# A change to a kernel

A Trainium2 kernel in Tile for eight cores. Each change is traced through the code before it is run; then its result is given, and at the end why.

## The inputs

From the reference program:

~~~python
D_MODEL = 2048
BATCH = 1
SEQ = 256
DEPTH = 1
S5_WIDTH = D_MODEL // 2
S5_GROUP = 16
S5_GROUPS = S5_WIDTH // S5_GROUP
S5_STATE = 64
LRU_WIDTH = D_MODEL // 2
LRU_BLOCKS = 16
LRU_BLOCK = LRU_WIDTH // LRU_BLOCKS
CONV_WIDTH = 4
LRU_C = 8.0
HEAD_DIM = 128
N_HEADS = 8
ATTN_WIDTH = N_HEADS * HEAD_DIM
Q_BLOCK = 128
N_BRANCH = 3
D_FF = 4 * D_MODEL
IN_COLS = S5_WIDTH + LRU_WIDTH + 3 * ATTN_WIDTH + N_BRANCH * D_MODEL
EPS = 1e-6
kernel_name = "hybrid_s5_rglru_stickbreak_gated"
~~~

## The kernel

This version passes the check below.

~~~python
import contextlib
import itertools
import math
from concourse import mybir, bass
bf = mybir.dt.bfloat16
f32 = mybir.dt.float32
i32 = mybir.dt.int32
AX = ("core_a", "core_b", "hbm")
OP = mybir.AluOpType
AF = mybir.ActivationFunctionType
MAGIC = 12582912.0
TWO_PI = 2.0 * math.pi
def input_shard_spec():
    return {
        "s5_lam_re": (None, AX, None), "s5_lam_im": (None, AX, None), "s5_log_dt": (None, AX),
        "s5_b_re": (None, AX, None, None), "s5_b_im": (None, AX, None, None),
        "s5_c_re": (None, AX, None, None), "s5_c_im": (None, AX, None, None),
        "s5_d": (None, AX), "s5_w_glu": (None, None, AX), "s5_b_glu": (None, AX),
        "lru_conv_w": (None, None, AX), "lru_conv_b": (None, AX),
        "lru_w_r": (None, AX, None, None), "lru_b_r": (None, AX, None),
        "lru_w_i": (None, AX, None, None), "lru_b_i": (None, AX, None), "lru_lambda": (None, AX),
        "w_br_s5": (None, None, AX), "w_br_lru": (None, None, AX), "w_br_attn": (None, None, AX),
        "w_out": (None, None, AX), "norm_mlp_g": (None, AX),
        "w_up": (None, None, AX), "w_down": (None, AX, None),
    }
def kernel(tc, ins, outs):
    nc = tc.nc
    out = outs[0]
    with contextlib.ExitStack() as st:
        pool = st.enter_context(tc.sbuf_pool(name="sb", bufs=1))
        pp = st.enter_context(tc.psum_pool(name="ps", bufs=1))
        wpool = st.enter_context(tc.sbuf_pool(name="wp", bufs=1))
        es = contextlib.ExitStack()
        early = es.enter_context(tc.sbuf_pool(name="early", bufs=1))
        prs = contextlib.ExitStack()
        prep = prs.enter_context(tc.sbuf_pool(name="prep", bufs=1))
        late = None
        def G(shape, dt, name):
            return pool.tile(shape, dt, name=name)
        def P(shape, dt, name, bufs=1):
            return prep.tile(shape, dt, name=name, bufs=bufs)
        def T(shape, dt, name, bufs=1):
            return (late or early).tile(shape, dt, name=name, bufs=bufs)
        BANKS = {"a": 3, "b": 2, "c": 3}
        ring = itertools.cycle("acacacbb")
        def ps(shape, dt=f32, tag=None):
            tag = tag or next(ring)
            return pp.tile(shape, dt, name="ps" + tag, tag="ps" + tag, bufs=BANKS[tag])
        def W(shape, name, offset):
            return wpool.tile(shape, bf, name=name, offset=offset)
        st.enter_context(tc.manual_schedule(engines={mybir.EngineType.PE, mybir.EngineType.Pool, mybir.EngineType.SP}))
        ge_all = G([128, 8, 256], bf, "ge_all")
        y_all = [G([128, 8, 256], bf, f"y_all{b}") for b in range(3)]
        m_all = [G([128, 8, 2, 128], bf, f"m_all{h}") for h in range(2)]
        hg_all = [G([128, 8, 2, 128], bf, f"hg_all{h}") for h in range(2)]
        shared = [ge_all, *y_all, *m_all, *hg_all]
        V = nc.vector
        ident = G([128, 128], bf, "ident")
        nc.gpsimd.memset(ident[:], 1.0)
        nc.gpsimd.affine_select(out=ident[:], in_=ident[:], pattern=[[-1, 128]], compare_op=OP.is_equal, fill=0.0, base=0, channel_multiplier=1)
        ti = T([128, 64], i32, "ti")
        nc.gpsimd.iota(ti[:], pattern=[[1, 64]], base=0, channel_multiplier=0)
        tf = T([128, 64], f32, "tf")
        nc.vector.tensor_copy(out=tf[:], in_=ti[:])
        mod16 = G([128, 128], i32, "mod16")
        nc.gpsimd.iota(mod16[:], pattern=[[1, 128]], base=0, channel_multiplier=15)
        nc.vector.tensor_scalar(out=mod16[:], in0=mod16[:], scalar1=15, scalar2=None, op0=OP.bitwise_and)
        ones16 = G([128, 128], f32, "ones16")
        nc.vector.tensor_scalar(out=ones16[:], in0=mod16[:], scalar1=0, scalar2=None, op0=OP.is_equal)
        mC = T([128, 2], f32, "mC")
        mi = T([128, 2], i32, "mi")
        nc.gpsimd.iota(mi[:], pattern=[[16, 2]], base=0, channel_multiplier=1)
        V.tensor_scalar(out=mi[:], in0=mi[:], scalar1=16, scalar2=None, op0=OP.bitwise_and)
        V.tensor_scalar(out=mC[:], in0=mi[:], scalar1=0, scalar2=None, op0=OP.is_equal)
        mB = T([128, 2], f32, "mB")
        nc.gpsimd.memset(mB[:], 1.0)
        nc.gpsimd.affine_select(out=mB[:], in_=mB[:], pattern=[[-64, 2]], compare_op=OP.is_ge, fill=0.0, base=0, channel_multiplier=1)
        nc.gpsimd.affine_select(out=mB[:], in_=mB[:], pattern=[[64, 2]], compare_op=OP.is_ge, fill=0.0, base=63, channel_multiplier=-1)
        m4 = T([128, 4], f32, "m4")
        nc.gpsimd.memset(m4[:], 1.0)
        nc.gpsimd.affine_select(out=m4[:], in_=m4[:], pattern=[[-32, 4]], compare_op=OP.is_ge, fill=0.0, base=0, channel_multiplier=1)
        nc.gpsimd.affine_select(out=m4[:], in_=m4[:], pattern=[[32, 4]], compare_op=OP.is_ge, fill=0.0, base=31, channel_multiplier=-1)
        cmask = T([128, 128], bf, "cmask")
        nc.gpsimd.memset(cmask[:], 0.0)
        nc.gpsimd.affine_select(out=cmask[:], in_=cmask[:], pattern=[[-1, 128]], compare_op=OP.is_gt, fill=-2e5, base=0, channel_multiplier=1)
        neghalf = G([128, 2], f32, "neghalf")
        nc.gpsimd.memset(neghalf[:], -0.5)
        zerosf = T([128, 256], f32, "zerosf")
        nc.vector.memset(zerosf[:], 0.0)
        tbl0 = nc.scalar.preload_act_table_set("natural_log_exp_and_others")
        SYNC = mybir.DependencyInfo(mybir.DependencyClass.Sync, mybir.DependencyReason.DATA)
        hist = []
        def load(dst, src, us, paced=True, hold=None):
            d = nc.sync.dma_start(out=dst, in_=src)
            if hold is not None:
                tc.add_manual_dep(d.ins, hold.ins.name, SYNC, reason="after the exchange is sent")
            if paced:
                acc = 0.0
                for i in range(len(hist) - 1, -1, -1):
                    if acc >= 2.4:
                        tc.add_manual_dep(d.ins, hist[i][0].ins.name, SYNC, reason="bounded DMA queue")
                        break
                    acc += hist[i][1]
            hist.append((d, us))
        pid = nc.sync.partition_id()
        x2 = ins["x"][0].rearrange("(h p) n -> p h n", p=128)
        xt = P([128, 2, 2048], bf, "xt")
        for h in range(2):
            for c in range(2):
                load(xt[:, h, c * 1024:(c + 1) * 1024], x2[:, h, c * 1024:(c + 1) * 1024], 0.78, False)
        w_in = ins["w_in"][0].rearrange("(j p) n -> p j n", p=128)
        wn = [W([128, 16, 128], f"wn{i}", 4096 * i) for i in range(5)]
        wg = [W([128, 16, 256], f"wg{i}", 20480 + 8192 * i) for i in range(3)]
        def load_n(i, parts=1, paced=True):
            n = 16 // parts
            for q in range(parts):
                load(wn[i][:, n * q:n * q + n], w_in[:, n * q:n * q + n, bass.ds(pid * 128 + 1024 * i, 128)], 2.92 / parts, paced)
        load_n(0, 2, False)
        RA = T([25, 128], bf, "RA")
        RB = T([17, 128], bf, "RB")
        nc.scalar.dma_start(out=RA[16:20, :], in_=ins["s5_lam_re"][0].rearrange("(a g) p -> a (g p)", g=2))
        nc.scalar.dma_start(out=RA[20:24, :], in_=ins["s5_lam_im"][0].rearrange("(a g) p -> a (g p)", g=2))
        ldt = T([4, 2], bf, "ldt")
        nc.scalar.dma_start(out=ldt[:], in_=ins["s5_log_dt"][0].rearrange("(a g) -> a g", g=2))
        nc.scalar.dma_start(out=RA[0:16, :], in_=ins["norm_mix_g"][0].rearrange("(a b) -> a b", b=128))
        nc.scalar.dma_start(out=RA[24:25, :], in_=ins["lru_lambda"][:])
        gq = nc.gpsimd
        Bn = T([128, 2, 4, 16], bf, "Bn")
        Cn = T([128, 2, 64], bf, "Cn")
        for i, n in enumerate(("s5_b_re", "s5_b_im")):
            gq.dma_start(out=Bn[:, i], in_=ins[n][0].rearrange("(k g) p c -> (g p) k c", g=2))
        for i, n in enumerate(("s5_c_re", "s5_c_im")):
            gq.dma_start(out=Cn[:, i], in_=ins[n][0].rearrange("g c p -> (g c) p"))
        for b in range(3):
            nc.sync.dma_start(out=RB[2 * b:2 * b + 2, :], in_=ins["b_gate"][0, bass.ds(pid * 256 + 2048 * b, 256)].rearrange("(c d) -> c d", d=128))
        for i in (2, 3, 4, 1):
            load_n(i)
        wglu = G([128, 8, 128], bf, "wglu")
        load(wglu[:], ins["s5_w_glu"][0].rearrange("(j p) n -> p j n", p=128), 1.46)
        for i in (2, 1, 0):
            for q in range(2):
                load(wg[i][:, 8 * q:8 * q + 8], w_in[:, 8 * q:8 * q + 8, bass.ds(pid * 256 + 5120 + 2048 * i, 256)], 1.6)
        wbr = [G([128, 8, 256], bf, f"wbr{i}") for i in range(3)]
        for i, n in ((2, "w_br_attn"), (1, "w_br_lru"), (0, "w_br_s5")):
            load(wbr[i][:], ins[n][0].rearrange("(j p) n -> p j n", p=128), 1.6)
        xo = G([128, 2, 256], bf, "xo")
        load(xo[:], x2[:, :, bass.ds(pid * 256, 256)], 0.4)
        wout = G([128, 16, 256], bf, "wout")
        wo = ins["w_out"][0].rearrange("(j p) n -> p j n", p=128)
        for q in range(2):
            load(wout[:, 8 * q:8 * q + 8], wo[:, 8 * q:8 * q + 8], 1.6)
        wup = G([128, 16, 1024], bf, "wup")
        wu = ins["w_up"][0].rearrange("(j p) n -> p j n", p=128)
        def load_up(q, hold=None):
            for k in range(2):
                load(wup[:, 8 * k:8 * k + 8, 256 * q:256 * q + 256], wu[:, 8 * k:8 * k + 8, 256 * q:256 * q + 256], 1.6, hold=hold if k == 0 else None)
        wdn = [W([128, 8, 512], f"wdn{q}", (0, 8192, 20480, 28672)[q]) for q in range(4)]
        wd = ins["w_down"][0].rearrange("(j p) n -> p j n", p=128)
        def load_dn(q, hold=None):
            for k in range(2):
                load(wdn[q][:, 4 * k:4 * k + 4], wd[:, 4 * k:4 * k + 4, 512 * q:512 * q + 512], 1.6, hold=hold if k == 0 else None)
        warm = ps([128, 128], tag="c")
        for _ in range(70):
            nc.tensor.matmul(warm[:], lhsT=ident[:], rhs=ident[:], start=True, stop=True)
        R3 = T([4, 2, 64], bf, "R3")
        nc.vector.tensor_copy(out=R3[:], in_=ldt[:].unsqueeze(2).to_broadcast([4, 2, 64]))
        pT = ps([128, 29], bf, tag="b")
        nc.tensor.transpose(out=pT[:, 4:29], in_=RA[:], identity=ident[0:25, 0:25])
        nc.tensor.transpose(out=pT[:, 0:4], in_=R3[:].rearrange("a b c -> a (b c)"), identity=ident[0:4, 0:4])
        pc = G([128, 29], f32, "pc")
        V.tensor_copy(out=pc[:], in_=pT[:])
        g1 = lambda j: pc[:, 4 + j:5 + j]
        ss = T([128, 2, 2], f32, "ss")
        junk = P([128, 1024], bf, "junk")
        junk2 = P([128, 1024], bf, "junk2")
        for h in range(2):
            nc.scalar.activation(out=junk[:], in_=xt[:, h, 1024:2048], func=AF.Square, scale=2048 ** -0.5, accum_out=ss[:, h, 0:1])
            V.scalar_tensor_tensor(out=junk2[:], in0=xt[:, h, 0:1024], scalar=1.0 / 2048, in1=xt[:, h, 0:1024], op0=OP.mult, op1=OP.mult, accum_out=ss[:, h, 1:2])
        ms = T([128, 2], f32, "ms")
        rstd1 = T([128, 2], f32, "rstd1")
        diag = T([128, 2, 128], bf, "diag")
        xT = G([128, 16, 256], bf, "xT")
        for h in range(2):
            V.tensor_scalar(out=ms[:, h:h + 1], in0=ss[:, h, 0:1], scalar1=ss[:, h, 1:2], scalar2=1e-6, op0=OP.add, op1=OP.add)
            pw_i = nc.gpsimd.tensor_tensor(out=rstd1[:, h:h + 1], in0=ms[:, h:h + 1], in1=neghalf[:, 0:1], op=OP.pow)
            V.tensor_scalar(out=diag[:, h], in0=ident[:], scalar1=rstd1[:, h:h + 1], scalar2=None, op0=OP.mult)
        NOSYNC = mybir.DependencyInfo(mybir.DependencyClass.NoSync, mybir.DependencyReason.DATA)
        def after(inst, *prev):
            for p in prev:
                tc.add_manual_dep(inst.ins, p.ins.name, NOSYNC, reason="issue order")
            return inst
        def late_dma(out, in_):
            after(nc.gpsimd.dma_start(out=out, in_=in_), pw_i)
        late_dma(out=RB[9:10, :], in_=ins["s5_d"][:])
        late_dma(out=RB[10:14, :], in_=ins["lru_conv_w"][0])
        late_dma(out=RB[14:15, :], in_=ins["lru_conv_b"][:])
        late_dma(out=RB[15:16, :], in_=ins["lru_b_r"][:].rearrange("a b c -> a (b c)"))
        late_dma(out=RB[16:17, :], in_=ins["lru_b_i"][:].rearrange("a b c -> a (b c)"))
        late_dma(out=RB[8:9, :], in_=ins["s5_b_glu"][:])
        late_dma(out=RB[6:8, :], in_=ins["norm_mlp_g"][0].rearrange("(a b) -> a b", b=128))
        wrn = T([128, 2, 64], bf, "wrn")
        for i, n in enumerate(("lru_w_r", "lru_w_i")):
            late_dma(out=wrn[:, i], in_=ins[n][0].rearrange("n j k -> (n j) k"))
        for j in range(16):
            px = ps([128, 256], tag="a")
            for h in range(2):
                nc.tensor.matmul(px[:, 128 * h:128 * h + 128], lhsT=xt[:, h, 128 * j:128 * j + 128], rhs=diag[:, h], start=True, stop=True)
            if j % 2:
                V.tensor_scalar(out=xT[:, j], in0=px[:], scalar1=g1(j), scalar2=None, op0=OP.mult)
            else:
                nc.scalar.activation(out=xT[:, j], in_=px[:], func=AF.Copy, scale=g1(j))
        def proj(w, c0=0, rev=False):
            p = ps([128, 256], tag="a")
            for j in range(16):
                nc.tensor.matmul(p[:], lhsT=w[:, j, c0:c0 + 128], rhs=xT[:, j], start=(j == 0), stop=(j == 15))
            return p
        pu = proj(wn[0])
        us = T([128, 256], bf, "us")
        nc.scalar.activation(out=us[:], in_=pu[:], func=AF.Copy)
        lam = pc[:, 28:29]
        la = T([128, 8], f32, "la")
        V.scalar_tensor_tensor(out=la[:, 0:1], in0=lam, scalar=-1.0, in1=lam, op0=OP.mult, op1=OP.max)
        after(nc.scalar.activation(out=la[:, 1:2], in_=la[:, 0:1], func=AF.Exp, scale=-1.0), tbl0)
        ln_i = nc.scalar.activation(out=la[:, 2:3], in_=la[:, 1:2], func=AF.Ln, bias=1.0)
        nc.vector.tensor_scalar(out=la[:, 3:4], in0=lam, scalar1=-1.0, scalar2=0.0, op0=OP.mult, op1=OP.max)
        nc.vector.tensor_scalar(out=la[:, 4:5], in0=la[:, 3:4], scalar1=la[:, 2:3], scalar2=-4.0, op0=OP.add, op1=OP.mult)
        mlru = la[:, 4:5]
        V.tensor_scalar(out=la[:, 5:6], in0=mlru, scalar1=2.0, scalar2=None, op0=OP.mult)
        mlru2 = la[:, 5:6]
        lre, lim, ldtc = pc[:, 20:24], pc[:, 24:28], pc[:, 0:4]
        sp = T([128, 24, 4], f32, "sp")
        S = lambda i: sp[:, i, :]
        dt_, zr, fr = S(0), S(1), S(2)
        after(nc.scalar.activation(out=dt_, in_=ldtc, func=AF.Exp), tbl0)
        V.tensor_tensor(out=zr, in0=lre, in1=dt_, op=OP.mult)
        V.tensor_tensor(out=S(3), in0=lim, in1=dt_, op=OP.mult)
        V.tensor_scalar(out=S(3), in0=S(3), scalar1=1.0 / TWO_PI, scalar2=None, op0=OP.mult)
        V.tensor_scalar(out=S(4), in0=S(3), scalar1=MAGIC, scalar2=MAGIC, op0=OP.add, op1=OP.subtract)
        V.tensor_tensor(out=fr, in0=S(3), in1=S(4), op=OP.subtract)
        pw = T([128, 3, 4, 4], f32, "pw")
        jb = tf[:, 1:5].unsqueeze(2).to_broadcast([128, 4, 4])
        V.tensor_tensor(out=pw[:, 2], in0=jb, in1=zr.unsqueeze(1).to_broadcast([128, 4, 4]), op=OP.mult)
        V.tensor_tensor(out=pw[:, 0], in0=jb, in1=fr.unsqueeze(1).to_broadcast([128, 4, 4]), op=OP.mult)
        V.tensor_scalar(out=pw[:, 1], in0=pw[:, 0], scalar1=0.25, scalar2=None, op0=OP.add)
        rnd0 = T([128, 2, 4, 4], f32, "rnd0")
        V.tensor_scalar(out=rnd0[:], in0=pw[:, 0:2], scalar1=MAGIC, scalar2=MAGIC, op0=OP.add, op1=OP.subtract)
        V.tensor_tensor(out=rnd0[:], in0=pw[:, 0:2], in1=rnd0[:], op=OP.subtract)
        rj = T([128, 4, 4], f32, "rj")
        rj_i = nc.scalar.activation(out=rj[:], in_=pw[:, 2], func=AF.Exp)
        ph = P([128, 2, 4, 64], f32, "ph")
        rnd = P([128, 2, 4, 64], f32, "rnd")
        V.tensor_tensor(out=ph[:, 0], in0=tf[:].unsqueeze(1).to_broadcast([128, 4, 64]), in1=rnd0[:, 0, 3].unsqueeze(2).to_broadcast([128, 4, 64]), op=OP.mult)
        V.tensor_scalar(out=ph[:, 1], in0=ph[:, 0], scalar1=0.25, scalar2=None, op0=OP.add)
        V.tensor_scalar(out=rnd[:], in0=ph[:], scalar1=MAGIC, scalar2=MAGIC, op0=OP.add, op1=OP.subtract)
        V.tensor_tensor(out=rnd[:], in0=ph[:], in1=rnd[:], op=OP.subtract)
        KS = TWO_PI * (1 - 1e-7)
        tbl1 = after(nc.scalar.preload_act_table_set("silu_and_others"), rj_i, ln_i)
        tr = T([128, 2, 4, 4], f32, "tr")
        after(nc.scalar.activation(out=S(5), in_=fr, func=AF.Sin, scale=math.pi), tbl1)
        tr_i = nc.scalar.activation(out=tr[:], in_=rnd0[:], func=AF.Sin, scale=KS)
        tab = T([128, 2, 4, 64], bf, "tab")
        tab_i = nc.scalar.activation(out=tab[:], in_=rnd[:], func=AF.Sin, scale=KS)
        th_i = nc.scalar.activation(out=S(6), in_=zr, func=AF.Tanh, scale=0.5)
        for i_ in (tr_i, tab_i, th_i):
            after(i_, tbl1)
        after(nc.scalar.preload_act_table_set("gelu_apprx_tanh_and_others"), tab_i, th_i, tr_i)
        lp = T([128, 2, 4, 4], f32, "lp")
        V.tensor_tensor(out=lp[:, 0], in0=rj[:], in1=tr[:, 1], op=OP.mult)
        V.tensor_tensor(out=lp[:, 1], in0=rj[:], in1=tr[:, 0], op=OP.mult)
        dec = T([128, 4, 2, 64], f32, "dec")
        nc.gpsimd.tensor_copy(out=dec[:].rearrange("p k i m -> p k (i m)"), in_=rj[:, 3].unsqueeze(2).to_broadcast([128, 4, 128]))
        nc.gpsimd.memset(dec[:, :, :, 0:1], 0.0)
        cexp = P([128, 2, 2, 64], bf, "cexp")
        V.tensor_tensor(out=cexp[:], in0=Cn[:].unsqueeze(2).to_broadcast([128, 2, 2, 64]), in1=mC[:].unsqueeze(1).unsqueeze(3).to_broadcast([128, 2, 2, 64]), op=OP.mult)
        pct = ps([128, 2, 4, 32], tag="b")
        for i in range(2):
            nc.tensor.matmul(pct[:, i].rearrange("p a b -> p (a b)"), lhsT=cexp[:, i].rearrange("p a b -> p (a b)"), rhs=ident[:], start=True, stop=True)
        ct = P([128, 2, 4, 32], f32, "ct")
        nc.scalar.activation(out=ct[:], in_=pct[:], func=AF.Copy)
        cpad = P([128, 2, 4, 128], bf, "cpad")
        nc.gpsimd.memset(cpad[:], 0.0)
        for k in range(4):
            for i in range(2):
                nc.scalar.activation(out=cpad[:, i, k, 32 * k:32 * k + 32], in_=pct[:, i, k], func=AF.Copy, scale=(1.0, -1.0)[i])
        cab = T([128, 2, 4, 4, 32], bf, "cab")
        u4 = P([128, 2, 4, 4, 32], f32, "u4")
        cb4 = lambda i: ct[:, i].unsqueeze(1).to_broadcast([128, 4, 4, 32])
        lb4 = lambda i: lp[:, i].unsqueeze(3).to_broadcast([128, 4, 4, 32])
        nc.gpsimd.tensor_tensor(out=u4[:, 0], in0=cb4(0), in1=lb4(0), op=OP.mult)
        nc.gpsimd.tensor_tensor(out=u4[:, 1], in0=cb4(1), in1=lb4(1), op=OP.mult)
        nc.gpsimd.tensor_tensor(out=cab[:, 0], in0=u4[:, 0], in1=u4[:, 1], op=OP.subtract)
        u5 = P([128, 2, 4, 4, 32], f32, "u5")
        nc.gpsimd.tensor_tensor(out=u5[:, 0], in0=cb4(0), in1=lb4(1), op=OP.mult)
        nc.gpsimd.tensor_tensor(out=u5[:, 1], in0=cb4(1), in1=lb4(0), op=OP.mult)
        nc.gpsimd.tensor_tensor(out=cab[:, 1], in0=u5[:, 0], in1=u5[:, 1], op=OP.add)
        cst = contextlib.ExitStack()
        cc = cst.enter_context(tc.collective(replica_groups=[list(range(8))], shared_outs=[t[:] for t in shared], sems=len(shared)))
        sems = iter(cc.sems)
        def exch(dst, src, **kw):
            sem = next(sems)
            inc = cc.remote_dma_broadcast_einops(dst, src, remote_sem=sem, **kw)
            trig = cc.last_trigger
            cc.wait_inc(sem, inc, acquire=[dst])
            return trig
        qk = T([128, 2, 256], bf, "qk")
        def qkproj(i):
            p = proj(wn[2 + i])
            if i == 0:
                nc.scalar.activation(out=qk[:, i], in_=p[:], func=AF.Copy)
            else:
                V.tensor_copy(out=qk[:, i], in_=p[:])
        qkproj(0)
        qkproj(1)
        V.tensor_scalar(out=S(7), in0=S(6), scalar1=-1.0, scalar2=1.0, op0=OP.mult, op1=OP.add)
        V.reciprocal(out=S(8), in_=S(7))
        V.scalar_tensor_tensor(out=S(9), in0=S(6), scalar=2.0, in1=S(8), op0=OP.mult, op1=OP.mult)
        V.scalar_tensor_tensor(out=S(10), in0=S(5), scalar=-2.0, in1=S(5), op0=OP.mult, op1=OP.mult)
        V.scalar_tensor_tensor(out=S(11), in0=S(10), scalar=1.0, in1=S(9), op0=OP.add, op1=OP.mult)
        nre, nim = S(12), lp[:, 1, 0]
        V.tensor_tensor(out=nre, in0=S(11), in1=S(10), op=OP.add)
        V.tensor_tensor(out=S(13), in0=lre, in1=lre, op=OP.mult)
        V.tensor_tensor(out=S(14), in0=lim, in1=lim, op=OP.mult)
        V.tensor_tensor(out=S(13), in0=S(13), in1=S(14), op=OP.add)
        V.reciprocal(out=S(14), in_=S(13))
        V.tensor_tensor(out=S(15), in0=nre, in1=lre, op=OP.mult)
        V.tensor_tensor(out=S(16), in0=nim, in1=lim, op=OP.mult)
        V.tensor_tensor(out=S(15), in0=S(15), in1=S(16), op=OP.add)
        V.tensor_tensor(out=S(17), in0=nim, in1=lre, op=OP.mult)
        V.tensor_tensor(out=S(18), in0=nre, in1=lim, op=OP.mult)
        V.tensor_tensor(out=S(17), in0=S(17), in1=S(18), op=OP.subtract)
        kre, kim = S(19), S(20)
        V.tensor_tensor(out=kre, in0=S(15), in1=S(14), op=OP.mult)
        V.tensor_tensor(out=kim, in0=S(17), in1=S(14), op=OP.mult)
        pbb = P([128, 2, 4, 4, 16], f32, "pbb")
        t4 = P([128, 2, 3, 4, 16], f32, "t4")
        bc = lambda a: a.unsqueeze(2).to_broadcast([128, 4, 16])
        def cmul(o_re, o_im, a_re, a_im, b_re, b_im, t0, t1):
            V.tensor_tensor(out=o_re, in0=a_re, in1=b_re, op=OP.mult)
            V.tensor_tensor(out=t0, in0=a_im, in1=b_im, op=OP.mult)
            V.tensor_tensor(out=o_im, in0=a_re, in1=b_im, op=OP.mult)
            V.tensor_tensor(out=t1, in0=a_im, in1=b_re, op=OP.mult)
            V.tensor_tensor(out=o_re, in0=o_re, in1=t0, op=OP.subtract)
            V.tensor_tensor(out=o_im, in0=o_im, in1=t1, op=OP.add)
        cmul(pbb[:, 0, 0], pbb[:, 1, 0], Bn[:, 0], Bn[:, 1], bc(kre), bc(kim), t4[:, 0, 0], t4[:, 1, 0])
        b3 = lambda i: pbb[:, i, 0].unsqueeze(1).to_broadcast([128, 3, 4, 16])
        l3 = lambda i: lp[:, i, 0:3].unsqueeze(3).to_broadcast([128, 3, 4, 16])
        cmul(pbb[:, 0, 1:4], pbb[:, 1, 1:4], b3(0), b3(1), l3(0), l3(1), t4[:, 0], t4[:, 1])
        pbe = P([128, 32, 2, 16], bf, "pbe")
        V.tensor_tensor(out=pbe[:], in0=pbb[:].rearrange("p i j k c -> p (i j k) c").unsqueeze(2).to_broadcast([128, 32, 2, 16]),
                        in1=mB[:].unsqueeze(1).unsqueeze(3).to_broadcast([128, 32, 2, 16]), op=OP.mult)
        pbf = pbe[:].rearrange("p (i j k) g c -> p i j k (g c)", i=2, j=4)
        bT = T([128, 2, 4, 128], bf, "bT")
        for i in range(2):
            pb = ps([128, 4, 128], tag="b")
            for j in range(4):
                for k in range(4):
                    nc.tensor.matmul(pb[32 * k:32 * k + 32, j], lhsT=pbf[:, i, j, k], rhs=ident[:], start=True, stop=True, tile_position=(0, 32 * k))
            if i:
                V.tensor_copy(out=bT[:, i], in_=pb[:])
            else:
                nc.scalar.activation(out=bT[:, i], in_=pb[:], func=AF.Copy)
        pv = ps([128, 2, 128], tag="a")
        vv = T([128, 2, 128], bf, "vv")
        for h in range(2):
            for j in range(16):
                nc.tensor.matmul(pv[:, h], lhsT=xT[:, j, 128 * h:128 * h + 128], rhs=wn[4][:, j], start=(j == 0), stop=(j == 15))
        nc.scalar.activation(out=vv[:], in_=pv[:], func=AF.Copy, scale=0.5)
        pT = ps([128, 17], bf, tag="b")
        nc.tensor.transpose(out=pT[:], in_=RB[:], identity=ident[0:17, 0:17])
        pd = G([128, 17], f32, "pd")
        V.tensor_copy(out=pd[:], in_=pT[:])
        hb = G([128, 12], f32, "hb")
        V.tensor_scalar(out=hb[:, 0:9], in0=pd[:, 0:9], scalar1=0.5, scalar2=None, op0=OP.mult)
        V.tensor_scalar(out=hb[:, 9:11], in0=pd[:, 15:17], scalar1=0.5, scalar2=None, op0=OP.mult)
        g2 = lambda c: pd[:, 6 + c:7 + c]
        dg = T([128, 128], bf, "dg")
        V.tensor_scalar(out=dg[:], in0=ident[:], scalar1=pd[:, 9:10], scalar2=None, op0=OP.mult)
        u4k = T([128, 4, 256], bf, "u4k")
        for k in range(4):
            V.tensor_scalar(out=u4k[:, k], in0=us[:], scalar1=m4[:, k:k + 1], scalar2=None, op0=OP.mult)
        u4j = u4k[:].rearrange("p k (m j) -> p k j m", j=4)
        usj = us[:].rearrange("p (m j) -> p j m", j=4)
        pS = ps([128, 4, 2, 64], tag="b")
        for k in range(4):
            for i in range(2):
                for j in range(4):
                    nc.tensor.matmul(pS[:, k, i], lhsT=bT[:, i, 3 - j], rhs=u4j[:, k, j], start=(j == 0), stop=(j == 3))
        cb = tab[:, 1].unsqueeze(2).to_broadcast([128, 4, 2, 64])
        sb_ = tab[:, 0].unsqueeze(2).to_broadcast([128, 4, 2, 64])
        mc = T([128, 4, 2, 64], f32, "mc")
        msn = T([128, 4, 2, 64], f32, "msn")
        V.tensor_tensor(out=mc[:], in0=pS[:], in1=cb, op=OP.mult)
        V.tensor_tensor(out=msn[:], in0=pS[:], in1=sb_, op=OP.mult)
        V.tensor_tensor(out=mc[:, :, 0], in0=mc[:, :, 0], in1=msn[:, :, 1], op=OP.add)
        V.tensor_tensor(out=mc[:, :, 1], in0=mc[:, :, 1], in1=msn[:, :, 0], op=OP.subtract)
        gs = T([128, 4, 2, 64], bf, "gs")
        fl = lambda t: t[:].rearrange("p a b c -> p (a b c)")
        V.tensor_tensor_scan(out=fl(gs), data0=fl(dec), data1=fl(mc), initial=0.0, op0=OP.mult, op1=OP.add)
        dc = T([128, 4, 2, 64], bf, "dc")
        ds = T([128, 4, 2, 64], bf, "ds")
        V.tensor_tensor(out=dc[:], in0=gs[:], in1=cb, op=OP.mult)
        V.tensor_tensor(out=ds[:], in0=gs[:], in1=sb_, op=OP.mult)
        V.tensor_tensor(out=dc[:, :, 0], in0=dc[:, :, 0], in1=ds[:, :, 1], op=OP.subtract)
        V.scalar_tensor_tensor(out=dc[:, :, 1], in0=dc[:, :, 1], scalar=-1.0, in1=ds[:, :, 0], op0=OP.mult, op1=OP.subtract)
        kt = T([128, 4, 128], bf, "kt")
        pk = ps([128, 4, 128], tag="b")
        for tau in range(4):
            for k in range(4):
                for i in range(2):
                    nc.tensor.matmul(pk[32 * k:32 * k + 32, tau], lhsT=pbf[:, i, tau, k], rhs=cpad[:, i, k], start=(i == 0), stop=(i == 1), tile_position=(0, 32 * k))
        nc.scalar.activation(out=kt[:], in_=pk[:], func=AF.Copy)
        py = ps([128, 4, 64], tag="b")
        nc.tensor.matmul(py[:], lhsT=kt[:, 0], rhs=usj, start=True, stop=False)
        for j in range(4):
            for tau in range(1, j + 1):
                nc.tensor.matmul(py[:, j], lhsT=kt[:, tau], rhs=usj[:, j - tau], start=False, stop=False)
        wri = T([128, 2, 2, 64], bf, "wri")
        nc.gpsimd.memset(wri[:], 0.0)
        for g in range(2):
            nc.gpsimd.tensor_copy(out=wri[64 * g:64 * g + 64, :, g], in_=wrn[64 * g:64 * g + 64])
        prs.close()
        prs = contextlib.ExitStack()
        prep = prs.enter_context(tc.sbuf_pool(name="att", bufs=1, reuse_waits="tile"))
        ya = P([128, 256], bf, "ya")
        wts = {}
        def att_z(b):
            K = 128 * (b + 1)
            pz = ps([128, 256], tag="c")
            if b:
                nc.tensor.matmul(pz[:, :128], lhsT=qk[:, 0, 128:256], rhs=qk[:, 1, :128], start=True, stop=True)
            nc.tensor.matmul(pz[:, K - 128:K], lhsT=qk[:, 0, 128 * b:K], rhs=qk[:, 1, K - 128:K], start=True, stop=False)
            nc.tensor.matmul(pz[:, K - 128:K], lhsT=ident[:], rhs=cmask[:], start=False, stop=True)
            tk = P([128, 256], f32, f"tk{b}")
            nc.scalar.activation(out=tk[:, :K], in_=pz[:, :K], func=AF.Tanh, scale=0.5 * 128 ** -0.5)
            kp = P([128, 256], f32, f"kp{b}")
            V.tensor_scalar(out=kp[:, :K], in0=tk[:, :K], scalar1=-0.5, scalar2=0.5, op0=OP.mult, op1=OP.add)
            ip = P([128, 257], f32, f"ip{b}")
            V.memset(ip[:, K:K + 1], 1.0)
            V.tensor_tensor_scan(out=ip[:, 0:K][:, ::-1], data0=kp[:, 0:K][:, ::-1], data1=zerosf[:, :K], initial=1.0, op0=OP.mult, op1=OP.add)
            wt = P([128, 256], bf, f"wt{b}")
            V.tensor_tensor(out=wt[:, :K], in0=ip[:, 1:K + 1], in1=ip[:, 0:K], op=OP.subtract)
            wts[b] = wt
        def att_t(b):
            pt = ps([128, 2, 128], bf, tag="c")
            wT = P([128, 2, 128], bf, f"wT{b}")
            for kb in range(b + 1):
                nc.tensor.transpose(out=pt[:, kb], in_=wts[b][:, 128 * kb:128 * kb + 128], identity=ident[:])
            nc.scalar.activation(out=wT[:, :b + 1], in_=pt[:, :b + 1], func=AF.Copy)
            wts[b] = wT
        def att_o(b):
            po = ps([128, 128], tag="c")
            for kb in range(b + 1):
                nc.tensor.matmul(po[:], lhsT=vv[:, kb], rhs=wts[b][:, kb], start=(kb == 0), stop=(kb == b))
            nc.scalar.activation(out=ya[:, 128 * b:128 * b + 128], in_=po[:], func=AF.Copy)
        att_z(0)
        att_z(1)
        pl = proj(wn[1])
        xc = P([128, 256], f32, "xc")
        cw = lambda k: pd[:, 10 + k:11 + k]
        V.tensor_scalar(out=xc[:], in0=pl[:], scalar1=cw(3), scalar2=pd[:, 14:15], op0=OP.mult, op1=OP.add)
        for s in (1, 2):
            V.scalar_tensor_tensor(out=xc[:, s:], in0=pl[:, :256 - s], scalar=cw(3 - s), in1=xc[:, s:], op0=OP.mult, op1=OP.add)
        xcb = P([128, 256], bf, "xcb")
        V.scalar_tensor_tensor(out=xc[:, 3:], in0=pl[:, :253], scalar=cw(0), in1=xc[:, 3:], op0=OP.mult, op1=OP.add)
        V.tensor_copy(out=xcb[:], in_=xc[:])
        for j in range(4):
            for k in range(4):
                for i in range(2):
                    nc.tensor.matmul(py[32 * k:32 * k + 32, j, 1:64], lhsT=cab[:, i, j, k], rhs=dc[:, k, i, 0:63], start=False, stop=False, tile_position=(0, 32 * k))
        nc.tensor.matmul(py[:], lhsT=dg[:], rhs=usj, start=False, stop=True)
        ge = T([128, 256], bf, "ge")
        nc.scalar.activation(out=ge[:].rearrange("p (m j) -> p j m", j=4), in_=py[:], func=AF.Gelu_apprx_tanh)
        ge4 = T([128, 256], bf, "ge4")
        V.tensor_scalar(out=ge4[:], in0=ge[:], scalar1=0.25, scalar2=None, op0=OP.mult)
        exch(ge_all[:], ge[:], repeat="R p f -> S p R f")
        gt = G([128, 3, 2, 256], bf, "gt")
        def gate(b, c):
            p = proj(wg[b], 128 * c)
            nc.scalar.activation(out=gt[:, b, c], in_=p[:], func=AF.Tanh, scale=0.5, bias=hb[:, 2 * b + c:2 * b + c + 1])
        gate(2, 0)
        att_t(0)
        pri = ps([128, 2, 256], tag="c")
        tri = P([128, 2, 256], f32, "tri")
        for i in range(2):
            nc.tensor.matmul(pri[:, i], lhsT=wri[:, i].rearrange("p a b -> p (a b)"), rhs=xcb[:], start=True, stop=True)
            nc.scalar.activation(out=tri[:, i], in_=pri[:, i], func=AF.Tanh, scale=0.5, bias=hb[:, 9 + i:10 + i])
        tl = P([128, 256], f32, "tl")
        nc.scalar.activation(out=tl[:], in_=tri[:, 0], func=AF.Tanh, scale=mlru, bias=mlru)
        e2 = P([128, 2, 256], f32, "e2")
        nc.scalar.activation(out=e2[:, 1], in_=tri[:, 0], func=AF.Exp, scale=mlru2, bias=mlru2)
        nc.scalar.activation(out=e2[:, 0], in_=tri[:, 0], func=AF.Exp, scale=mlru, bias=mlru)
        s2l = P([128, 256], f32, "s2l")
        V.scalar_tensor_tensor(out=s2l[:], in0=e2[:, 1], scalar=1.0, in1=tl[:], op0=OP.add, op1=OP.mult)
        sq = P([128, 256], f32, "sq")
        nc.scalar.activation(out=sq[:], in_=s2l[:], func=AF.Sqrt, scale=-1.0)
        gx = P([128, 256], f32, "gx")
        V.scalar_tensor_tensor(out=gx[:], in0=tri[:, 1], scalar=1.0, in1=xc[:], op0=OP.add, op1=OP.mult)
        V.scalar_tensor_tensor(out=gx[:], in0=gx[:], scalar=0.25, in1=sq[:], op0=OP.mult, op1=OP.mult)
        yl = P([128, 256], bf, "yl")
        V.tensor_tensor_scan(out=yl[:], data0=e2[:, 0], data1=gx[:], initial=0.0, op0=OP.mult, op1=OP.add)
        gate(2, 1)
        att_o(0)
        att_t(1)
        gate(1, 0)
        att_o(1)
        y2t = exch(y_all[2][:], ya[:], repeat="R p f -> S p R f")
        pz = ps([128, 256], tag="b")
        for j in range(8):
            nc.tensor.matmul(pz[:], lhsT=wglu[:, j], rhs=ge_all[:, j], start=(j == 0), stop=(j == 7))
        tz = T([128, 256], bf, "tz")
        nc.scalar.activation(out=tz[:], in_=pz[:], func=AF.Tanh, scale=0.5, bias=hb[:, 8:9])
        ysf = T([128, 256], bf, "ysf")
        V.scalar_tensor_tensor(out=ysf[:], in0=tz[:], scalar=1.0, in1=ge4[:], op0=OP.add, op1=OP.mult)
        exch(y_all[0][:], ysf[:], repeat="R p f -> S p R f")
        y1t = exch(y_all[1][:], yl[:], repeat="R p f -> S p R f")
        gate(1, 1)
        gate(0, 0)
        gate(0, 1)
        prs.close()
        es.close()
        late = st.enter_context(tc.sbuf_pool(name="late", bufs=1, reuse_waits="tile"))
        fg = T([128, 256], bf, "fg")
        fgv = ins["final_norm_g"].rearrange("(c f) -> c f", c=8)
        hres = [T([128, 256], bf, f"hres{h}") for h in range(2)]
        erec = [T([128, 8, 256], bf, f"erec{h}") for h in range(2)]
        fall = [T([128, 2048], bf, f"fall{h}") for h in range(2)]
        hts = []
        hT = T([128, 2, 2, 128], bf, "hT")
        hgl = T([128, 2, 2, 128], bf, "hgl")
        load_up(0, y1t)
        trig = []
        for h in range(2):
            tsl = slice(128 * h, 128 * h + 128)
            mt = T([128, 3, 2, 128], bf, f"mt{h}")
            for b in (2, 1, 0):
                p = ps([128, 2, 128])
                for c in range(2):
                    for j in range(8):
                        nc.tensor.matmul(p[:, c], lhsT=wbr[b][:, j, 128 * c:128 * c + 128], rhs=y_all[b][:, j, tsl], start=(j == 0), stop=(j == 7))
                V.scalar_tensor_tensor(out=mt[:, b], in0=gt[:, b, :, tsl], scalar=1.0, in1=p[:], op0=OP.add, op1=OP.mult)
                if b == 1:
                    V.tensor_tensor(out=mt[:, 1], in0=mt[:, 1], in1=mt[:, 2], op=OP.add)
            mg = T([128, 2, 128], bf, f"mg{h}")
            V.tensor_tensor(out=mg[:], in0=mt[:, 1], in1=mt[:, 0], op=OP.add)
            trig.append(exch(m_all[h][:], mg[:], repeat="R p c f -> S p R c f"))
        for h in range(2):
            ph2 = [ps([128, 128]) for _ in range(2)]
            for c in range(2):
                nc.tensor.matmul(ph2[c][:], lhsT=xo[:, h, 128 * c:128 * c + 128], rhs=ident[:], start=True, stop=False)
                for j in range(16):
                    nc.tensor.matmul(ph2[c][:], lhsT=wout[:, j, 128 * c:128 * c + 128], rhs=m_all[h][:, j // 2, j % 2], start=False, stop=(j == 15))
                nc.scalar.activation(out=hgl[:, h, c], in_=ph2[c][:], func=AF.Copy, scale=g2(c))
            trig.append(exch(hg_all[h][:], hgl[:, h], repeat="R p c f -> S p R c f"))
            for c in range(2):
                V.tensor_copy(out=hT[:, h, c], in_=ph2[c][:])
        def h_tokens(h):
            pt = ps([128, 2, 128], bf)
            for c in range(2):
                nc.tensor.transpose(out=pt[:, c], in_=hT[:, h, c], identity=ident[:])
            ht = T([128, 256], bf, f"ht{h}")
            V.tensor_copy(out=ht[:], in_=pt[:].rearrange("p a b -> p (a b)"))
            hts.append(ht)
        load_up(1, trig[3])
        load_up(2)
        load_up(3)
        for q in range(4):
            load_dn(q)
        for c in range(8):
            nc.sync.dma_start(out=fg[16 * c:16 * c + 16, :], in_=fgv[c:c + 1, :].to_broadcast([16, 256]))
        cst.close()
        shared = [*hres, *erec, *fall]
        with tc.collective(replica_groups=[list(range(8))], shared_outs=[t[:] for t in shared], sems=8) as cc:
            sems = iter(cc.sems)
            junk = T([128, 256], bf, "junk")
            hid = T([128, 2, 8, 128], bf, "hid")
            eb = [T([128, 2048], bf, f"eb{h}") for h in range(2)]
            def up(m, h):
                p = ps([128, 128])
                for j in range(16):
                    nc.tensor.matmul(p[:], lhsT=wup[:, j, 128 * m:128 * m + 128], rhs=hg_all[h][:, j // 2, j % 2], start=(j == 0), stop=(j == 15))
                rl = T([128, 128], bf, "rl", 2)
                nc.scalar.activation(out=rl[:], in_=p[:], func=AF.Relu)
                V.tensor_tensor(out=hid[:, h, m], in0=rl[:], in1=rl[:], op=OP.mult)
            def down(n, h):
                p = ps([128, 512])
                for m in range(8):
                    nc.tensor.matmul(p[:], lhsT=hid[:, h, m], rhs=wdn[n][:, m], start=(m == 0), stop=(m == 7))
                o = 512 * n
                V.tensor_copy(out=eb[h][:, o:o + 256], in_=p[:, 0:256])
                nc.scalar.activation(out=eb[h][:, o + 256:o + 512], in_=p[:, 256:512], func=AF.Copy)
            for m in range(0, 8, 2):
                for h in range(2):
                    up(m, h)
                    up(m + 1, h)
                    if m == 2:
                        h_tokens(h)
                        exch(hres[h][:], hts[h][:], rearrange="R (S t) f -> S (R t) f")
            rs = [T([128, 4], f32, f"rs{h}") for h in range(2)]
            for h in range(2):
                nc.scalar.activation(out=junk[:], in_=hres[h][:], func=AF.Square, accum_out=rs[h][:, 0:1])
                pr = ps([128, 1])
                nc.tensor.matmul(pr[:], lhsT=ones16[:], rhs=rs[h][:, 0:1], start=True, stop=True)
                V.tensor_scalar(out=rs[h][:, 1:2], in0=pr[:], scalar1=1.0 / 2048, scalar2=1e-6, op0=OP.mult, op1=OP.add)
                V.reciprocal(out=rs[h][:, 2:3], in_=rs[h][:, 1:2])
            h2 = [T([128, 256], f32, f"h2{h}") for h in range(2)]
            rf = [T([128, 4], f32, f"rf{h}") for h in range(2)]
            def send(h, q):
                exch(erec[h][64 * q:64 * q + 64], eb[h][:, 1024 * q:1024 * q + 1024], rearrange="R (S t) (c f) -> S (c t) R f", sizes={"c": 4, "t": 16})
            def owner_sum(h, q):
                pr_ = slice(64 * q, 64 * q + 64)
                pe = ps([128, 256])
                for r in range(8):
                    nc.tensor.matmul(pe[pr_], lhsT=ident[pr_, pr_], rhs=erec[h][pr_, r], start=(r == 0), stop=(r == 7), tile_position=(64 * q, 64 * q))
                V.scalar_tensor_tensor(out=h2[h][pr_], in0=pe[pr_], scalar=rs[h][pr_, 2:3], in1=hres[h][pr_], op0=OP.mult, op1=OP.add)
            def finish(h):
                nc.scalar.activation(out=junk[:], in_=h2[h][:], func=AF.Square, accum_out=rf[h][:, 0:1])
                pr = ps([128, 1])
                nc.tensor.matmul(pr[:], lhsT=ones16[:], rhs=rf[h][:, 0:1], start=True, stop=True)
                V.tensor_scalar(out=rf[h][:, 1:2], in0=pr[:], scalar1=1.0 / 2048, scalar2=1e-6, op0=OP.mult, op1=OP.add)
                nc.gpsimd.tensor_tensor(out=rf[h][:, 2:3], in0=rf[h][:, 1:2], in1=neghalf[:, 0:1], op=OP.pow)
                fo = T([128, 256], bf, f"fo{h}")
                V.scalar_tensor_tensor(out=fo[:], in0=h2[h][:], scalar=rf[h][:, 2:3], in1=fg[:], op0=OP.mult, op1=OP.mult)
                exch(fall[h][:], fo[:], repeat="R (c t) f -> S (R t) (c f)", sizes={"c": 8, "t": 16})
                nc.sync.dma_start(out=out[0, 128 * h:128 * h + 128, :], in_=fall[h][:])
            down(0, 0)
            down(1, 0)
            send(0, 0)
            down(2, 0)
            down(3, 0)
            send(0, 1)
            owner_sum(0, 0)
            down(0, 1)
            down(1, 1)
            send(1, 0)
            owner_sum(0, 1)
            down(2, 1)
            finish(0)
            owner_sum(1, 0)
            down(3, 1)
            send(1, 1)
            owner_sum(1, 1)
            finish(1)
~~~

## The check

Each version is built for the chip and then run in the instruction-level simulator with its race detector on. The run must end, and the outputs must be finite and agree with the reference within bounds. A version can fail by a data race, a semaphore race, a deadlock, NaN or inf, wrong values, a read of memory that it has not written, or a refusal by the build. The simulator fills memory that was never written with NaN and refuses most reads of bytes that still belong to an earlier tile. Tile gives a tile its slot at its first write; tiles of one tag take their slots in the order in which the code first writes them, while other ready work may be reordered; a deadlock over slots is found when the kernel is built. The race detector takes semaphore waits and drains, with what follows from them, as order. Queue order serves between TensorE's matmuls and transposes, except in the row-tile case below; on another engine it does not order a compute instruction's write after an earlier compute instruction's read, whatever the distance. It also counts as data races, when nothing orders them, two engines on one PSUM bank and 32-partition quadrant, reads included; two matmuls from different row tiles of one tiling mode into one bank and quadrant; and two Pool instructions in which different Q7 cores both read or both write the same 16 partitions, the cores being counted from each operand's start partition. A wait on an engine's compute instruction covers its earlier compute instructions. Most reads of SBUF or PSUM bytes last written under another tensor's name are refused, padding included.

## Change 1, to the kernel above

~~~diff
--- before.py
+++ after.py
@@ -21,7 +21,7 @@
         "lru_w_i": (None, AX, None, None), "lru_b_i": (None, AX, None), "lru_lambda": (None, AX),
         "w_br_s5": (None, None, AX), "w_br_lru": (None, None, AX), "w_br_attn": (None, None, AX),
         "w_out": (None, None, AX), "norm_mlp_g": (None, AX),
-        "w_up": (None, None, AX), "w_down": (None, AX, None),
+        "w_up": (None, None, AX), "w_down": (None, None, AX),
     }
 def kernel(tc, ins, outs):
     nc = tc.nc
@@ -151,14 +151,14 @@
             load(wout[:, 8 * q:8 * q + 8], wo[:, 8 * q:8 * q + 8], 1.6)
         wup = G([128, 16, 1024], bf, "wup")
         wu = ins["w_up"][0].rearrange("(j p) n -> p j n", p=128)
-        def load_up(q, hold=None):
+        def load_up(q, hold=None, parts=(0, 1)):
+            for k in parts:
+                load(wup[:, 8 * k:8 * k + 8, 256 * q:256 * q + 256], wu[:, 8 * k:8 * k + 8, 256 * q:256 * q + 256], 1.6, hold=hold if k == parts[0] else None)
+        wdn = [W([128, 2, 8, 256], f"wdn{q}", (0, 8192, 20480, 28672)[q]) for q in range(4)]
+        wd = ins["w_down"][0].rearrange("(r m p) n -> p r m n", p=128, m=8)
+        def load_dn(q):
             for k in range(2):
-                load(wup[:, 8 * k:8 * k + 8, 256 * q:256 * q + 256], wu[:, 8 * k:8 * k + 8, 256 * q:256 * q + 256], 1.6, hold=hold if k == 0 else None)
-        wdn = [W([128, 8, 512], f"wdn{q}", (0, 8192, 20480, 28672)[q]) for q in range(4)]
-        wd = ins["w_down"][0].rearrange("(j p) n -> p j n", p=128)
-        def load_dn(q, hold=None):
-            for k in range(2):
-                load(wdn[q][:, 4 * k:4 * k + 4], wd[:, 4 * k:4 * k + 4, 512 * q:512 * q + 512], 1.6, hold=hold if k == 0 else None)
+                load(wdn[q][:, k], wd[:, :, 2 * q + k], 1.6)
         warm = ps([128, 128], tag="c")
         for _ in range(70):
             nc.tensor.matmul(warm[:], lhsT=ident[:], rhs=ident[:], start=True, stop=True)
@@ -519,15 +519,16 @@
         prs.close()
         es.close()
         late = st.enter_context(tc.sbuf_pool(name="late", bufs=1, reuse_waits="tile"))
-        fg = T([128, 256], bf, "fg")
-        fgv = ins["final_norm_g"].rearrange("(c f) -> c f", c=8)
-        hres = [T([128, 256], bf, f"hres{h}") for h in range(2)]
-        erec = [T([128, 8, 256], bf, f"erec{h}") for h in range(2)]
-        fall = [T([128, 2048], bf, f"fall{h}") for h in range(2)]
+        fgb = T([128, 256], bf, "fgb")
+        fgv = ins["final_norm_g"][bass.ds(pid * 256, 256)].rearrange("(a f) -> a f", a=1)
+        hid_all = [[T([128, 8, 2, 128], bf, f"hid_all{m}{h}") for h in range(2)] for m in range(4)]
+        sq_all = T([128, 8, 2], f32, "sq_all")
+        fall = [W([128, 8, 258], f"fall{h}", 36864 + 4128 * h) for h in range(2)]
         hts = []
         hT = T([128, 2, 2, 128], bf, "hT")
         hgl = T([128, 2, 2, 128], bf, "hgl")
-        load_up(0, y1t)
+        load_up(0)
+        load_up(1, y1t)
         trig = []
         for h in range(2):
             tsl = slice(128 * h, 128 * h + 128)
@@ -560,20 +561,21 @@
             ht = T([128, 256], bf, f"ht{h}")
             V.tensor_copy(out=ht[:], in_=pt[:].rearrange("p a b -> p (a b)"))
             hts.append(ht)
-        load_up(1, trig[3])
-        load_up(2)
+        load_up(2, trig[0], (0,))
+        load_up(2, trig[3], (1,))
         load_up(3)
         for q in range(4):
             load_dn(q)
-        for c in range(8):
-            nc.sync.dma_start(out=fg[16 * c:16 * c + 16, :], in_=fgv[c:c + 1, :].to_broadcast([16, 256]))
+        nc.sync.dma_start(out=fgb[:], in_=fgv.to_broadcast([128, 256]))
         cst.close()
-        shared = [*hres, *erec, *fall]
-        with tc.collective(replica_groups=[list(range(8))], shared_outs=[t[:] for t in shared], sems=8) as cc:
+        shared = [*itertools.chain(*hid_all), sq_all, *fall]
+        ring = itertools.cycle("ac")
+        with tc.collective(replica_groups=[list(range(8))], shared_outs=[t[:] for t in shared], sems=len(shared)) as cc:
             sems = iter(cc.sems)
             junk = T([128, 256], bf, "junk")
             hid = T([128, 2, 8, 128], bf, "hid")
-            eb = [T([128, 2048], bf, f"eb{h}") for h in range(2)]
+            sq_own = T([128, 2], f32, "sq_own")
+            ri = T([128, 4], f32, "ri")
             def up(m, h):
                 p = ps([128, 128])
                 for j in range(16):
@@ -581,62 +583,46 @@
                 rl = T([128, 128], bf, "rl", 2)
                 nc.scalar.activation(out=rl[:], in_=p[:], func=AF.Relu)
                 V.tensor_tensor(out=hid[:, h, m], in0=rl[:], in1=rl[:], op=OP.mult)
-            def down(n, h):
-                p = ps([128, 512])
-                for m in range(8):
-                    nc.tensor.matmul(p[:], lhsT=hid[:, h, m], rhs=wdn[n][:, m], start=(m == 0), stop=(m == 7))
-                o = 512 * n
-                V.tensor_copy(out=eb[h][:, o:o + 256], in_=p[:, 0:256])
-                nc.scalar.activation(out=eb[h][:, o + 256:o + 512], in_=p[:, 256:512], func=AF.Copy)
-            for m in range(0, 8, 2):
-                for h in range(2):
-                    up(m, h)
-                    up(m + 1, h)
-                    if m == 2:
-                        h_tokens(h)
-                        exch(hres[h][:], hts[h][:], rearrange="R (S t) f -> S (R t) f")
-            rs = [T([128, 4], f32, f"rs{h}") for h in range(2)]
+            def up2(q, h):
+                up(2 * q, h)
+                up(2 * q + 1, h)
+                exch(hid_all[q][h][:], hid[:, h, 2 * q:2 * q + 2], repeat="R p c f -> S p R c f")
+            po = [ps([128, 256], tag="b") for h in range(2)]
+            def down(q, h):
+                for i in range(2):
+                    for r in range(8):
+                        nc.tensor.matmul(po[h][:], lhsT=hid_all[q][h][:, r, i], rhs=wdn[q][:, i, r], start=(q + r + i == 0), stop=(q == 3 and r == 7 and i == 1))
+            def finish(h):
+                h2 = T([128, 256], f32, f"h2{h}")
+                fo = T([128, 258], bf, f"fo{h}")
+                V.scalar_tensor_tensor(out=h2[:], in0=po[h][:], scalar=ri[:, 2 + h:3 + h], in1=hts[h][:], op0=OP.mult, op1=OP.add)
+                nc.scalar.activation(out=junk[:], in_=h2[:], func=AF.Square, accum_out=fo[:, 256:258].bitcast(f32))
+                V.tensor_tensor(out=fo[:, 0:256], in0=h2[:], in1=fgb[:], op=OP.mult)
+                exch(fall[h][:], fo[:], repeat="R p f -> S p R f")
+                rf = T([128, 4], f32, f"rf{h}")
+                V.tensor_reduce(out=rf[:, 0:1], in_=fall[h][:, :, 256:258].bitcast(f32).rearrange("p a b -> p (a b)"), axis=mybir.AxisListType.X, op=OP.add)
+                V.tensor_scalar(out=rf[:, 1:2], in0=rf[:, 0:1], scalar1=1.0 / 2048, scalar2=1e-6, op0=OP.mult, op1=OP.add)
+                nc.gpsimd.tensor_tensor(out=rf[:, 2:3], in0=rf[:, 1:2], in1=neghalf[:, 0:1], op=OP.pow)
+                fin = T([128, 8, 256], bf, f"fin{h}")
+                ov = out[0, 128 * h:128 * h + 128, :].rearrange("p (a b) -> p a b", a=8)
+                V.tensor_scalar(out=fin[:, 0:5], in0=fall[h][:, 0:5, 0:256], scalar1=rf[:, 2:3], scalar2=None, op0=OP.mult)
+                nc.scalar.activation(out=fin[:, 5:8], in_=fall[h][:, 5:8, 0:256], func=AF.Copy, scale=rf[:, 2:3])
+                nc.sync.dma_start(out=ov[:, 0:5], in_=fin[:, 0:5])
+                nc.sync.dma_start(out=ov[:, 5:8], in_=fin[:, 5:8])
+            for q, h in ((0, 0), (1, 0), (0, 1), (1, 1)):
+                up2(q, h)
             for h in range(2):
-                nc.scalar.activation(out=junk[:], in_=hres[h][:], func=AF.Square, accum_out=rs[h][:, 0:1])
-                pr = ps([128, 1])
-                nc.tensor.matmul(pr[:], lhsT=ones16[:], rhs=rs[h][:, 0:1], start=True, stop=True)
-                V.tensor_scalar(out=rs[h][:, 1:2], in0=pr[:], scalar1=1.0 / 2048, scalar2=1e-6, op0=OP.mult, op1=OP.add)
-                V.reciprocal(out=rs[h][:, 2:3], in_=rs[h][:, 1:2])
-            h2 = [T([128, 256], f32, f"h2{h}") for h in range(2)]
-            rf = [T([128, 4], f32, f"rf{h}") for h in range(2)]
-            def send(h, q):
-                exch(erec[h][64 * q:64 * q + 64], eb[h][:, 1024 * q:1024 * q + 1024], rearrange="R (S t) (c f) -> S (c t) R f", sizes={"c": 4, "t": 16})
-            def owner_sum(h, q):
-                pr_ = slice(64 * q, 64 * q + 64)
-                pe = ps([128, 256])
-                for r in range(8):
-                    nc.tensor.matmul(pe[pr_], lhsT=ident[pr_, pr_], rhs=erec[h][pr_, r], start=(r == 0), stop=(r == 7), tile_position=(64 * q, 64 * q))
-                V.scalar_tensor_tensor(out=h2[h][pr_], in0=pe[pr_], scalar=rs[h][pr_, 2:3], in1=hres[h][pr_], op0=OP.mult, op1=OP.add)
-            def finish(h):
-                nc.scalar.activation(out=junk[:], in_=h2[h][:], func=AF.Square, accum_out=rf[h][:, 0:1])
-                pr = ps([128, 1])
-                nc.tensor.matmul(pr[:], lhsT=ones16[:], rhs=rf[h][:, 0:1], start=True, stop=True)
-                V.tensor_scalar(out=rf[h][:, 1:2], in0=pr[:], scalar1=1.0 / 2048, scalar2=1e-6, op0=OP.mult, op1=OP.add)
-                nc.gpsimd.tensor_tensor(out=rf[h][:, 2:3], in0=rf[h][:, 1:2], in1=neghalf[:, 0:1], op=OP.pow)
-                fo = T([128, 256], bf, f"fo{h}")
-                V.scalar_tensor_tensor(out=fo[:], in0=h2[h][:], scalar=rf[h][:, 2:3], in1=fg[:], op0=OP.mult, op1=OP.mult)
-                exch(fall[h][:], fo[:], repeat="R (c t) f -> S (R t) (c f)", sizes={"c": 8, "t": 16})
-                nc.sync.dma_start(out=out[0, 128 * h:128 * h + 128, :], in_=fall[h][:])
-            down(0, 0)
-            down(1, 0)
-            send(0, 0)
-            down(2, 0)
-            down(3, 0)
-            send(0, 1)
-            owner_sum(0, 0)
-            down(0, 1)
-            down(1, 1)
-            send(1, 0)
-            owner_sum(0, 1)
+                h_tokens(h)
+                nc.scalar.activation(out=junk[:], in_=hts[h][:], func=AF.Square, accum_out=sq_own[:, h:h + 1])
+            exch(sq_all[:], sq_own[:], repeat="R p f -> S p R f")
+            for q, h in ((2, 0), (2, 1), (3, 0), (3, 1)):
+                up2(q, h)
+            V.tensor_reduce(out=ri[:, 0:2], in_=sq_all[:].rearrange("p r h -> p h r"), axis=mybir.AxisListType.X, op=OP.add)
+            V.tensor_scalar(out=ri[:, 0:2], in0=ri[:, 0:2], scalar1=1.0 / 2048, scalar2=1e-6, op0=OP.mult, op1=OP.add)
+            V.reciprocal(out=ri[:, 2:4], in_=ri[:, 0:2])
+            for q, h in ((0, 0), (1, 0), (0, 1), (1, 1), (2, 0), (3, 0)):
+                down(q, h)
+            finish(0)
             down(2, 1)
-            finish(0)
-            owner_sum(1, 0)
             down(3, 1)
-            send(1, 1)
-            owner_sum(1, 1)
             finish(1)
~~~

### Trace

1. Hunks in order.
 - `w_down` is sharded by columns: each core holds [8192, 256].
 - `load_up` gains `parts`. `wdn[q]` becomes [128, 2, 8, 256] at the same offsets. `wd` becomes `"(r m p) n -> p r m n"`.
 - Late pool: `hid_all` (8 tiles), `sq_all` and `fgb` replace `hres`, `erec` and `fg`. `fall` becomes two W tiles [128, 8, 258] at 36864 and 40992. `load_up(0)` loses its hold and `load_up(1, y1t)` takes it over.
 - `load_up(2, ...)` is split over `trig[0]` and `trig[3]`, and `fgb` takes one DMA.
 - The second collective takes `len(shared)` semaphores, the ring becomes "ac", and `sq_own` and `ri` are new.
 - `up2`, `po`, `down` and `finish` are rewritten, and `send`, `owner_sum` and `rs` go.

2. Does the new weight view match the hidden exchange? `wd` row = 1024r + 128m + p, with r = 8192/1024 = 8 values. `w_up` is column-sharded, so rank r produces hidden columns 1024r to 1024r+1023, and `up(m, h)` produces 128m to 128m+127 of them. `hid[:, h, 2 * q:2 * q + 2]` goes to `hid_all[q][h][:, r, i]`, m = 2q+i. `load(wdn[q][:, k], wd[:, :, 2 * q + k], 1.6)` puts m = 2q+k at index k, [128, 8, 256] on both sides. The matmul pairs `hid_all[q][h][:, r, i]` with `wdn[q][:, i, r]`. First trip: q=0, i=0, r=0, row 0. Middle: q=1, i=1, r=4, m=3, row 4480. Last: q=3, i=1, r=7, m=7, row 8064. All 64 blocks are used once per h, and the indices agree.

3. Accumulation flags. `start=(q + r + i == 0)` is true only at q=r=i=0, the first matmul for each h. The stop falls at i=1, r=7 of q=3, the last trip. The groups of `po[0]` and `po[1]` are open together: (0,0),(1,0),(0,1),(1,1),(2,0),(3,0),(2,1),(3,1). Does one `start` clear the other's bits? The Trainium skill's PSUM page says it clears the whole 2 KiB bank over the quadrants written. Each `po` is a tag "b" tile of its own, padded to a bank, so the two groups use two banks. Closed.

4. Can tag "b" deadlock? `BANKS["b"]` is 2, and both slots go to `po`. `ps` reads `ring` from the enclosing kernel, so `ring = itertools.cycle("ac")` takes effect for every later untagged call, `h_tokens` included. No later tile asks for "b". Earlier b tiles (the `ph2` sums of h = 0 among them) are read by V and ACT instructions that do not depend on `down`. The slots free up.

5. PSUM collisions: `finish(0)` reads `po[0]` on VectorE while PE fills `po[1]`, another bank. The `tile_position` row tiles of `owner_sum` are gone. No conflict.

6. Semaphores. The second collective lists 8 + 1 + 2 = 11 shared tensors. `exch` is called by `up2` 8 times, for `sq_all` once and by `finish` twice, 11 in all. `next(sems)` does not run out and each exchange has its own semaphore.

7. Cyclic waits. PE order: up2 (0,0),(1,0),(0,1),(1,1), token transposes, up2 (2,0),(2,1),(3,0),(3,1), then `down`. Every hidden exchange is sent before the first `down` needs it, on every core. On Pool, the `pow` of `finish(0)` needs `fall[0]`, sent by all cores before it in their own order. `finish(0)` needs `ri`, which needs the `sq_all` exchange, also earlier. SP: `trig` holds m0, m1, hg0, hg1, so `trig[3]` is the last of them. The data behind those triggers uses loads issued earlier on SP (`wbr`, `xo`, `wout`). `up2(2, h)` needs both halves of column block 2, held by `trig[0]` and `trig[3]`; both triggers precede `up2`. No cycle.

8. SBUF total, since it grows. Pool "sb": the eight exchange tensors 32768; `ident`, `mod16`, `ones16`, `neghalf` 1312; `wglu` 2048; `wbr` 12288; `xo` 1024; `wout` 8192; `wup` 32768; `pc`, `pd`, `hb` 288; `xT` 8192; `gt` 3072. Sum 101952. Pool "wp" ends at 40992 + 4128 = 45120 (64 more than before). Together 147072.
 - Late: `fgb` 512, `hid_all` 32768, `sq_all` 64, `hT` and `hgl` 2048, `mt` 3072, `mg` 1024, `ht` 1024, `junk` 512, `hid` 4096, `sq_own` and `ri` 64, `rl` 512, `h2` 2048, `fo` 1088, `rf` 64, `fin` 8192: 57088. Total 204160.
 - The SBUF page gives about 208 KiB, 212992. The early phase: early 27424 plus prep 33792 plus 147072 = 208288, also below, with about 4,500 left.

9. Does `fall` overwrite something live? `wg[2]` occupies 36864 to 45056, under both `fall` tiles. Its readers are `gate(2, 0)` and `gate(2, 1)`, long before. `wdn[3]` ends at 36864, so there is no overlap with the weights in use. A peer's remote write must come after this core's gate matmuls. `fall` is in `shared_outs` of the second collective; Tile tracks the earlier accessors of the bytes, and before any core can send `fall` it must have received hidden blocks from every core, each computed on PE after that core's gates. MATMULs complete in program order, by the TensorE page, so the reads are over. The order holds physically; how the collective's entry records it is not printed.

10. `hid_all` and `sq_all` reuse early and attention bytes in the late pool. They are fully written by eight ranks (8·2·128 elements, 8·2 floats) before any read, and `acquire=[dst]` follows each send. The pool keeps `reuse_waits="tile"`. No unwritten byte is read.

11. Bitcasts. `fo[:, 256:258].bitcast(f32)` starts at byte 512, a multiple of 4, and gives [128, 1] for `accum_out`. `fall[h][:, :, 256:258].bitcast(f32)` has row step 258 bf16 = 129 fp32 and offset 128; `fall[1]` starts at 40992, a multiple of 4. The rearrange merges an 8-long dim of step 129 with a dim of size 1, which describes one strided dim. Whether the builder merges a size-1 dim is not printed.

12. The exchange carries the float's two halves as bf16. The low half can spell a bf16 NaN pattern. Is that NaN on the way? The only compute reader of those bytes reads fp32, and the bf16 readers take `0:256`. A copy moves bytes; only a finiteness test on the DMA itself, by bf16, would object. Left as a residual risk.

13. Arithmetic. `sq_own[:, h]` is the token's sum of squares over own columns. The reduction over r of `"p r h -> p h r"` gives [128, 2]; scaled by 1/2048 plus 1e-6 and inverted, it is rstd². Relu squared scales by rstd², and `ri[:, 2 + h:3 + h]` multiplies `po[h]`, then `hts[h]` is added. The partition is the token throughout, since `h_tokens` transposes. `fo` holds h2·g and the sum of squares of h2; the total over ranks gives the final rstd. `fgb` holds this core's 256 gains, loaded on SP where `pid` lives. `ov` splits columns as 8·256, matching rank order; 0:5 and 5:8 cover all eight. The extra bf16 rounding is small.

14. Operand legality. The `finish` `scalar_tensor_tensor` has one PSUM input. The Pool `pow` touches only SBUF. `scale=rf[:, 2:3]` is a [128, 1] fp32 pointer as `g1(j)` is. Reductions write fp32. `ones16` is now unread, which harms nothing. `junk` is overwritten repeatedly on ACT, and Tile tracks the write-after-write.

15. Weighing: indices, flags, banks, semaphore counts and bytes agree. The riskiest new access is the remote write of `fall` over `wg[2]`, closed by its place in `shared_outs` and by the hidden exchange that comes first. Smaller risks are the packed fp32 in the bf16 exchange and the size-1 merge. The forecast is a pass.

Verdict before the run: it passes the check (chance of passing: 74 in 100).

### Result

The version produced NaN or inf.

~~~text
concourse.bass_interp.WorkerFailure: Worker process crashed during simulation: 4 (exit code 1), 6 (exit code 1), 7 (exit code 1)
Worker 4 raised bass_rust.NonfiniteError: fo0_1682 has 1 nan elements, 0.0030281007751937986%
(The other workers' errors are in this exception's `raised`, and on stderr.)
~~~

## Trying a fix

Step 12 of the trace names this fault as a residual risk. `fo0_1682` is `fo` of `finish(0)` on worker 4: one element of 128 · 258 = 33024 is 0.003028%. The bitcast `accum_out` leaves a float's low half there, which the bf16 exchange reads as NaN.

~~~diff
--- before.py
+++ after.py
@@ -597,9 +597,12 @@
                 fo = T([128, 258], bf, f"fo{h}")
                 V.scalar_tensor_tensor(out=h2[:], in0=po[h][:], scalar=ri[:, 2 + h:3 + h], in1=hts[h][:], op0=OP.mult, op1=OP.add)
-                nc.scalar.activation(out=junk[:], in_=h2[:], func=AF.Square, accum_out=fo[:, 256:258].bitcast(f32))
+                rf = T([128, 4], f32, f"rf{h}")
+                nc.scalar.activation(out=junk[:], in_=h2[:], func=AF.Square, accum_out=rf[:, 0:1])
+                V.tensor_copy(out=fo[:, 256:257], in_=rf[:, 0:1])
+                V.tensor_tensor(out=fo[:, 257:258], in0=rf[:, 0:1], in1=fo[:, 256:257], op=OP.subtract)
                 V.tensor_tensor(out=fo[:, 0:256], in0=h2[:], in1=fgb[:], op=OP.mult)
                 exch(fall[h][:], fo[:], repeat="R p f -> S p R f")
-                rf = T([128, 4], f32, f"rf{h}")
-                V.tensor_reduce(out=rf[:, 0:1], in_=fall[h][:, :, 256:258].bitcast(f32).rearrange("p a b -> p (a b)"), axis=mybir.AxisListType.X, op=OP.add)
+                V.tensor_reduce(out=rf[:, 2:4], in_=fall[h][:, :, 256:258].rearrange("p r h -> p h r"), axis=mybir.AxisListType.X, op=OP.add)
+                V.tensor_tensor(out=rf[:, 0:1], in0=rf[:, 2:3], in1=rf[:, 3:4], op=OP.add)
                 V.tensor_scalar(out=rf[:, 1:2], in0=rf[:, 0:1], scalar1=1.0 / 2048, scalar2=1e-6, op0=OP.mult, op1=OP.add)
                 nc.gpsimd.tensor_tensor(out=rf[:, 2:3], in0=rf[:, 1:2], in1=neghalf[:, 0:1], op=OP.pow)
~~~

Columns 256 and 257 now hold the sum rounded to bf16 and its remainder, both ordinary finite bf16 numbers; together they keep about 16 bits. The two totals are added before the mean. No tile is added, `rf` moves up only, and its reused columns follow a data chain. The strided reduction has the form already used for `sq_all`. What remains is a fault after the exchange that the crash hid, such as the reuse of `wg[2]` bytes by `fall`. Chance of passing: 80 in 100.

The patched version passed the check.

The run confirms that columns 256 and 257 held the NaN and that `fall` over `wg[2]` passes; no chip ran it. It is a cure: both columns now hold bf16 numbers. It gives up the fp32 sum for a bf16 pair, with two VectorE instructions before the send and one after the reduction. An fp32 `fo` and `fall`, bitcast to bf16 for compute, might be another place to mend, which was not run. The new lines before the send and those after it were tested only together.

## Why change 1 failed

The rule comes from the message: the check judges the elements of `fo0` as bf16, whatever the bytes stand for. The high half of a finite float is itself a finite bf16; the low half is sixteen mantissa bits, and 254 of their 65536 patterns spell NaN. Before the change the sum of squares stayed on its core in the fp32 `rf[h]`, and `fo` held only rounded bf16 numbers.

The message names no instruction; the send, whose operand is the whole tile, fits its count.

On a chip the copy moves bytes and `tensor_reduce` reads them as fp32, so only the checker objects.

The trace in hindsight. Step 12 reached the fault and dropped it: "only a finiteness test on the DMA itself, by bf16, would object. Left as a residual risk." Step 15 then ranked it below the `fall` overwrite and forecast a pass. The assumption was that only the fp32 reader of the bytes matters. Yet `fo[:]` is a bf16 operand of the exchange.

The odds were never counted. If the low halves are spread evenly, 254 NaN patterns in 65536, 128 tokens, two `h` and eight cores give about eight NaN elements, so failure was close to certain. Step 11 looked only at alignment and strides of the bitcast.

The sums of step 8, the 11 exchanges of step 6 and the block indices of step 2 hold. Step 11's doubt about merging the size-1 dim was not what failed; the patched version no longer merges it.

To carry over. When a change packs fp32 bytes into a bf16 tile that an exchange then moves as bf16, take the share of low-half patterns that spell NaN or inf and multiply it by the number of values sent, since the simulator judges the exchanged elements as bf16.
